# A change to a kernel

A Trainium2 kernel in raw Bass. Each change is traced through the code before it is run; then its result is given, and at the end why.

## The inputs

From the reference program:

~~~python
D_MODEL = 1024
BATCH = 1
SEQ = 1024
DEPTH = 1
CTX_LEN = 256
GRID_W = 64
GDN_HEADS = 4
GDN_DK = 128
GDN_DV = 128
GDN_CONV = 5
GDN_CHUNK = 64
DIFF_HEADS = 4
DIFF_DK = 64
DIFF_DV = 2 * DIFF_DK
Q_BLOCK = 128
ROPE_THETA = 10000.0
D_MIX = GDN_HEADS * GDN_DV + DIFF_HEADS * DIFF_DV
GDN_QK = GDN_HEADS * GDN_DK
GDN_QKV = 2 * GDN_QK + GDN_HEADS * GDN_DV
GDN_Z = GDN_HEADS * GDN_DV
GDN_GATES = 2 * GDN_HEADS
GDN_COLS = GDN_QKV + GDN_Z + 2 * GDN_GATES
DIFF_QK = DIFF_HEADS * 2 * DIFF_DK
DIFF_COLS = 2 * DIFF_QK + DIFF_HEADS * DIFF_DV
IN_COLS = GDN_COLS + DIFF_COLS
MOE_GROUPS = 4
EXPERTS_PER_GROUP = 8
N_EXPERTS = MOE_GROUPS * EXPERTS_PER_GROUP
TOPK_IN_GROUP = 2
D_EXPERT = 512
EXPERT_BLOCK = 128
LN_EPS = 1e-5
NORM_EPS = 1e-6
kernel_name = 'hybrid_gdn_diffattn_hmoe_block'
~~~

The reference program's inputs, by name, type and shape:

~~~text
x: float32 [1, 1024, 1024]
c: float32 [1, 1024]
ctx: float32 [1, 256, 1024]
c_ctx: float32 [1024]
w_ada: float32 [1, 1024, 6144]
b_ada: float32 [1, 6144]
w_in: float32 [1, 1024, 3600]
conv_w: float32 [1, 5, 1536]
gdn_a_log: float32 [1, 2, 4]
gdn_dt_bias: float32 [1, 2, 4]
gdn_norm_w: float32 [1, 128]
diff_lambda: float32 [1, 4, 64]
diff_norm_w: float32 [1, 128]
w_out: float32 [1, 1024, 1024]
ln1_g: float32 [1, 1024]
ln1_b: float32 [1, 1024]
w_router_group: float32 [1, 1024, 4]
b_router_group: float32 [1, 4]
w_router_expert: float32 [1, 1024, 32]
b_router_expert: float32 [1, 32]
w_expert_gate: float32 [1, 32, 1024, 512]
w_expert_up: float32 [1, 32, 1024, 512]
w_expert_down: float32 [1, 32, 512, 1024]
ln2_g: float32 [1, 1024]
ln2_b: float32 [1, 1024]
~~~

## The kernel

This version passes the check below. Parts that the changes do not touch are left out, as marked.

~~~python
import math
from contextlib import ExitStack, contextmanager
import numpy as np
import concourse.bass as bass
from concourse import mybir
F32 = mybir.dt.float32
I32 = mybir.dt.int32
F32R = mybir.dt.float32r
ALU = mybir.AluOpType
ACT = mybir.ActivationFunctionType
AX = mybir.AxisListType.X
P = 128
D = 1024
KD = D // P
SEQ, CTX = 1024, 256
TL, TC = SEQ // P, CTX // P
TT = TL + TC
TOK = SEQ + CTX
H = 4
HD = H * P
DK = 64
NC = 512
CONV = 5
NMOD = 6 * D
NG, NE, EG = 4, 32, 8
DE = 512
SUB = 32
SUBS = P // SUB
# ... lines 29 to 35 left out
HOT = 229312 - 4 * 4 * KD * DE
ALPHA = 2.0 ** 0.25
LN_EPS, NORM_EPS = 1e-5, 1e-6
LAM_INIT = 0.8 - 0.6 * math.exp(0.0)
GDN_GATES_AT = 4 * HD
DIFF_AT = GDN_GATES_AT + 16
TAIL_AT = [DIFF_AT + HD, DIFF_AT, DIFF_AT + 2 * HD, 3 * HD]
BIG = 1.0e30
GATE_KINDS = 5
G_DECAY, G_NEGC, G_EGC, G_ETOT, G_TAIL = range(GATE_KINDS)
LEVELS32 = 5
class Link:
    def __init__(self, eng, sem):
        self.eng, self.sem, self.base, self.n = eng, sem, 0, 0
# ... lines 50 to 63 left out
        self.base, self.n = start + count * per, 0
class Machine:
    def __init__(self, nc, dram):
        self.nc, self.dram = nc, dram
        self.top, self.limit = 16512, 229312
        self.high = 229312 - 4 * (H * TOK + TT * HD + TT * 16)
        self.psum = nc.alloc_psum_tensor("psum", [P, 8 * NC], F32)
        self.keep = {}
    def sb(self, name, shape, dt=F32):
        size = 4 * int(np.prod(shape[1:]))
        t = self.nc.alloc_sbuf_tensor_at(name, shape, dt, offset=self.top)
        self.top += -(-size // 32) * 32
        assert self.top <= self.limit, f"{name} ends at {self.top}"
        return t
    def bank(self, b, n=NC, at=0):
        return self.psum[:, b * NC + at:b * NC + at + n]
    def sem(self, name, lasting=False):
        s = self.nc.alloc_semaphore(name)
        if not lasting:
            self.phase_sems.append(s)
        return s
    def scratch(self, name, shape, dt=F32):
        self.dram[name] = self.nc.dram_tensor(name, shape, dt, kind="Internal").ap()
# ... lines 87 to 89 left out
        last = nc.tensor.matmul(out, a, b, start=(first and n == 0), stop=(final and n == 2))
# ... lines 91 to 97 left out
def layer_norm_stats(nc, dve, link, st, mv, src, plain=False):
    for c in range(2):
        last = nc.vector.bn_stats(st[:, c, :], src[:, c * NC:(c + 1) * NC])
    link(last, plain=plain)
    link(nc.vector.bn_aggr(mv[:, :], st[:, :, :].rearrange("p a b -> p (a b)")))
GROUPS = 3
GW = NMOD // GROUPS
PIECE = GW // 4
class Modulation:
    def __init__(self, m, g, bank, ring, part):
        self.m, self.g, self.bank, self.ring, self.part = m, g, bank, ring, part
        self.loaded = [m.sem(f"ada_loaded{g}_{u}") for u in range(len(ring))]
        self.product, self.kept, self.turned, self.cols_kept = (
            m.sem(f"ada_{n}{g}") for n in ("product", "kept", "turned", "cols_kept"))
        self.w = m.dram["w_ada"].rearrange("(k p) (g n) -> g k p n", p=P, n=GW)
    def load(self, sp, k):
        u, n = k % len(self.ring), k // len(self.ring)
        if n:
            sp.wait_ge(self.product, k - len(self.ring) + 1)
        sp.dma_start(self.ring[u][:, :], self.w[self.g, k]).then_inc(self.loaded[u], 16)
# ... lines 118 to 128 left out
    def turn(self, pe, chunks, banks):
        m = self.m
        pe.wait_ge(self.kept, 1)
        for j in range(4):
            for c in chunks:
                at = 32 * c
                last = m.nc.tensor.matmul(m.bank(banks[c], 2, 2 * j), self.part[at:at + 32, j * P:(j + 1) * P],
                                          m.keep["ident"][at:at + 32, at:at + 2], start=True, stop=True, tile_position=(at, 0))
        last.then_inc(self.turned, 1)
# ... lines 138 to 146 left out
        here = self.m.keep["modT"][:, scale * KD:(scale + 1) * KD, :]
# ... lines 148 to 154 left out
    m.keep.update(mask=mask, modT=modT, ident=mask[:, 0, :], ones=mask[:, 1, :], tri=[mask[:, 2, :], mask[:, 3, :]],
                  before=mask[:, 4, :], neg=[mask[:, 5, :], mask[:, 6, :]])
    m.keep.update(small=small, eps_ln=small[:, 68:69], eps_norm=small[:, 69:70])
    ident = m.keep["ident"]
    m.scratch("mod_rows", [6, D])
    m.keep["G"] = m.sb("G", [P, 2, TT, GATE_KINDS, H])
    m.base = m.top
# ... lines 162 to 166 left out
    xt = [nc.alloc_sbuf_tensor_at(f"xt{t}", [P, D], F32, offset=at + 4 * D * t) for t in range(TT)]
# ... lines 168 to 171 left out
    part = m.sb("ada_part", [P, PIECE])
# ... lines 173 to 176 left out
    st = m.sb("ln_st", [P, 2, 6])
    mv = [m.sb(f"ln_mv{u}", [P, 2]) for u in range(TT)]
    sd = [m.sb(f"ln_sd{u}", [P, 1]) for u in range(TT)]
# ... lines 180 to 182 left out
    loaded = [m.sem(f"x_loaded{u}") for u in range(TT)]
    stats, std, shifted, normed, turned = (m.sem("x_" + n) for n in ("stats", "std", "shifted", "normed", "turned"))
    low_kept, high_kept, headed, by_act, rested = (m.sem("x_" + n) for n in ("low_kept", "high_kept", "headed", "by_act", "rested"))
    own = m.sem("x_dve_link")
# ... lines 187 to 198 left out
            def load(t):
                sp.dma_start(xt[t][:, :], x[t]).then_inc(loaded[t], 16)
# ... lines 201 to 220 left out
            def deviation(t):
                act.wait_ge(stats, t + 1)
                nc.scalar.activation(sd[t][:, :], mv[t][:, 1:2], ACT.Sqrt, bias=m.keep["eps_ln"]).then_inc(std, 1)
            def norm(t):
                act.wait_ge(shifted, t + 1)
                nc.scalar.activation(xt[t][:, :], xt[t][:, :], ACT.Identity, scale=sd[t][:, :], bias=nb[t][:, :]).then_inc(normed, 1)
            def keep(t):
                act.wait_ge(turned, t + 1)
                nc.scalar.activation(kept_x(t, True), turned_x(t, True), ACT.Copy).then_inc(low_kept, 1)
# ... lines 230 to 253 left out
            def turn(t):
                pe.wait_ge(normed, t + 1)
                if t >= 3:
                    pe.wait_ge(low_kept, t - 2)
                    pe.wait_ge(high_kept, t - 2)
                for k in range(KD):
                    last = nc.tensor.transpose(turned_x(t, k < LOW_K)[:, k % LOW_K, :], xt[t][:, k * P:(k + 1) * P], ident)
                last.then_inc(turned, 1)
# ... lines 262 to 291 left out
            def keep(t):
                dve.wait_ge(turned, t + 1)
                nc.vector.tensor_copy(kept_x(t, False), turned_x(t, False)).then_inc(high_kept, 1)
# ... lines 295 to 328 left out
    m.top = m.after_hT
# ... lines 330 to 343 left out
    at, loaded = TAIL_AT[g], m.keep["wt_loaded"][g % 2]
# ... lines 345 to 348 left out
CH = 4
EARLY_ITEMS = 3
FIRST_TILES = [*range(TL, TT), *range(TL)]
def delta_inputs(m):
    nc, d, ident, hT_head, hT_rest = (m.nc, m.dram, m.keep["ident"], m.keep["hT_head"], m.keep["hT_rest"])
# ... lines 354 to 361 left out
    top = m.top
# ... lines 363 to 378 left out
    sd = m.sb("ssd", [P, TT])
# ... lines 380 to 384 left out
    turned, kept, summed, rooted = m.sem("c_turned"), m.sem("c_kept"), m.sem("c_summed"), m.sem("c_rooted")
    normed, returned, rekept = m.sem("c_normed"), m.sem("c_returned"), m.sem("c_rekept")
    own = m.sem("c_dve_link")
    PARTS = 3 * H
    QK = 2 * H
# ... lines 390 to 419 left out
                    pool.dma_start(d["qT" if c < H else "kT"][h], back[:, 0:tiles(c) * P]).then_inc(ch_stored, 16)
# ... lines 421 to 435 left out
            def turn(c):
                pe.wait_ge(silued, c + 1)
                pe.wait_ge(kept, c)
                for t in range(tiles(c)):
                    at = t * P + (gap if t >= TL else 0)
                    last = nc.tensor.transpose(m.psum[:, 3 * NC + t * P:3 * NC + (t + 1) * P],
                                               act_out[c % 2][:, at:at + P], ident)
                last.then_inc(turned, 1)
# ... lines 444 to 571 left out
    m.top = top
def token_inputs(m):
    nc, d, ident = m.nc, m.dram, m.keep["ident"]
    hT, wt, wt_rest = (m.keep["hT_head"], m.keep["hT_rest"]), m.keep["wt"], m.keep["wt_rest"]
    top, m.limit = m.top, m.high
# ... lines 577 to 587 left out
    stage = m.sb("d_stage", [P, HD])
# ... lines 589 to 598 left out
    g_loaded, g_own, folded, softened, gated, sums, rows_kept, rows_stored_, tailed, exped, exped_e, decayed = (
        m.sem("dg_" + n) for n in ("loaded", "own", "folded", "softened", "gated", "sums", "rows_kept", "rows_stored", "tailed", "exped",
                                   "exped_e", "decayed"))
# ... lines 602 to 607 left out
    read, roped, turned, turned_kept = (m.sem("d_" + n) for n in ("read", "roped", "turned", "turned_kept"))
    proj, headed, split = (m.keep["d_" + n] for n in ("proj", "headed", "split"))
    kept, stored = m.sem("d_kept"), m.sem("d_stored")
# ... lines 611 to 616 left out
    rows_stored, scaled = [m.sem(f"ada_rows_stored{g}") for g in range(2)], m.sem("ada_scaled")
    ADA_ITEMS = [[3, 3, 4, 5, 5, 6, 7, 8], [*range(10, 18)]]
    SHIFTS, SCALES = {2: 7, 3: 4}, {0: 5, 1: 6}
    own = m.sem("d_dve_link")
    stores = [(Q, t) for t in range(TL)] + [(Z, t) for t in range(TL)]
    def gate(k, r):
        return gates[:, :, :].rearrange("p t (k r h) -> p t k r h", k=2, r=2)[:, :, k, r, :]
# ... lines 624 to 737 left out
            def turn(n, g, t):
                pe.wait_ge(roped, n + 1)
                if n >= 2:
                    pe.wait_ge(turned_kept, n - 1)
                for h in range(H):
                    last = nc.tensor.transpose(m.bank(5 + n % 2, P, h * P), rc[:, h * P:(h + 1) * P], ident)
                last.then_inc(turned, 1)
                if n == ADA_ITEMS[1][0]:
                    ada[0].turn(pe, (2, 3), SHIFTS)
# ... lines 747 to 889 left out
    m.top = top
class Events:
    def __init__(self, m, label, names_of, lasting=False):
        self.names_of = names_of
        self.sems = [m.sem(f"{label}_{way}", lasting=lasting) for way in ("forward", "reverse")]
# ... lines 895 to 897 left out
        assert name in self.names_of(s)
# ... lines 899 to 904 left out
class DeltaAhead:
    def __init__(self, m):
        nc, base = m.nc, m.keep["wt_at"]
# ... lines 908 to 924 left out
    def load_k(self, sp, r, s):
        here = slice(self.tile(r, s) * P, (self.tile(r, s) + 1) * P)
# ... lines 927 to 932 left out
    def decay(self, act, r, s):
        self.pool_row.wait(act, "RM", r, s)
        for h in range(H):
            last = self.m.nc.scalar.activation(self.dec[r][:, h, :], self.rowb[r][s % 2][:, h, :], ACT.Exp,
                                               bias=self.m.keep["G"][:, r, s, G_DECAY, h:h + 1])
        self.act_front.done(last, "dec", r, s)
def delta_rule(m):
    nc, d = m.nc, m.dram
    G, ahead = m.keep["G"], m.keep["ahead"]
    m.top = m.base
    top = m.top
    R2 = range(2)
    m.scratch("o", [2, TT, P, HD])
    W = [P, H, P]
    Q = 4
    B32, B64 = P // Q, P // 2
    LAST = TT - 1
    def both(name, shape=W):
        return [m.sb(f"e_{name}{r}", shape) for r in R2]
    def ring(name, n, shape=W):
        return [[m.sb(f"e_{name}{r}{u}", shape) for u in range(n)] for r in R2]
# ... lines 954 to 960 stand in the diff
    Tc, TTc = ring("Tc", 2, [P, H, B32]), ring("TTc", 2, [P, H, B32])
    am = ring("am", 2, [P, LEVELS32, H, B32])
    T64, p64 = both("T64", [P, H, B64]), both("p64", [P, H, B64])
    A, B, C, Sb = (lambda r: r), (lambda r: 2 + r), (lambda r: 4 + r), (lambda r: 6 + r)
# ... lines 965 to 971 stand in the diff
        def of(s):
            return [n for n in always.split() if (n not in out.split() or with_out(s)) and (n not in last.split() or s < LAST)
                    and (n not in first.split() or s > 0)]
        return of
# ... lines 976 to 1009 left out
    def for_both(stage, s, least=0, most=LAST):
# ... lines 1011 to 1014 left out
    with nc.Block() as block:
        @block.sync
        def _(sp):
# ... lines 1018 to 1021 left out
            def load_kq(r, s):
# ... lines 1023 to 1025 left out
                here = slice(tile(r, s) * P, (tile(r, s) + 1) * P)
                for src, dst in ((d["kT"], kT), (d["qT"], qT))[:1 + with_out(s)]:
                    sp.dma_start(dst[r][s % 3][:, :, :], src[:, :, here].rearrange("h p n -> p h n")).then_inc(kq_loaded[r][s % 3], 16)
            def load_v(r, s):
                ago(dve_scan, sp, "R", r, s, 2)
                src = d["v"][tile(r, s)].rearrange("p (h n) -> p h n", h=H)
                sp.dma_start(vt[r][s % 2][:, :, :], src).then_inc(v_loaded[r][s % 2], 16)
            def load_k(r, s):
                ago(pe_scan, sp, "KV", r, s, 2)
                src = d["k"][tile(r, s)].rearrange("p (h n) -> p h n", h=H)
# ... lines 1036 to 1042 left out
            for n in ROUNDS:
# ... lines 1044 to 1052 left out
                for r, name in enumerate(("X4", "P5")):
                    if 0 <= n + 1 <= LAST:
                        after(name, 1, n)
                        load_v(r, n + 1)
                for r, name in enumerate(("Y5", "P6")):
# ... lines 1058 to 1065 stand in the diff
            def RM(r, s):
                ahead.mask_row(pool, r, s)
# ... lines 1068 to 1102 left out
        def _(pe):
# ... lines 1104 to 1139 left out
            def left(lv):
# ... lines 1141 to 1293 left out
        def _(dve):
# ... lines 1295 to 1366 left out
            for n in ROUNDS:
# ... lines 1368 to 1375 left out
                for_both(attn_, n + 1, TC)
                for_both(doubled(4), n)
                for_both(X5, n)
# ... lines 1379 to 1384 stand in the diff
    m.top = m.base
    m.keep["lg"] = m.sb("lg", [P, TL, NG + NE])
    m.keep["rb"] = m.sb("r_bias", [P, NG + NE])
    m.keep["ids"] = m.sb("r_ids", [P, TL])
    m.after = m.top
    w_out = m.keep["w_out"] = m.sb("w_out", [P, KD, D])
    nw = m.sb("nw", [P, 2])
    rep_mod = m.keep["rep_mod"] = m.sb("rep_mod", [P, D])
# ... lines 1393 to 1395 left out
    nw_ready = m.sem("nw_ready")
    w_scaled = m.sem("w_scaled")
    top = m.top
    m.scratch("od", [TL, P, HD])
    SC = float(DK) ** -0.5
    lamr = m.sb("lamr", [P, 4, DK])
# ... lines 1402 to 1408 stand in the diff
    mx = [[m.sb(f"f_mx{p}{c}", [P, 3]) for c in range(2)] for p in range(2)]
    rs = [[m.sb(f"f_rs{p}{c}", [P, 2]) for c in range(2)] for p in range(2)]
# ... lines 1411 to 1424 stand in the diff
        return m.psum[:, 3 * c * NC + a:3 * c * NC + z]
    with nc.Block() as block:
        @block.sync
# ... lines 1428 to 1442 stand in the diff
                             (rep_ln[:, :, :], d["rep_ln"].rearrange("p (w n) -> p w n", w=4)[:, 0:2, :]),
                             (w_route[:, :, :], d["w_route"].rearrange("(k p) n -> p k n", p=P))):
                sp.dma_start(dst, src).then_inc(w_loaded, 16)
            for t in range(TL):
# ... lines 1447 to 1462 stand in the diff
            def score(n, piece):
                t, h = divmod(n, H)
                if piece == 0:
                    if h == 0:
                        pe.wait_ge(q_loaded[t % 2], 16 * (t // 2) + 16)
# ... lines 1468 to 1473 left out
                for c in range(2):
                    rows = slice(c * DK, (c + 1) * DK)
                    last = nc.tensor.matmul(scores(c, key, key + w), qT[t % 2][rows, h, :], dkT[rows, h, key:key + w], start=True, stop=True)
                    if piece != 1:
                        last.then_inc((first_scored if piece == 0 else scored)[c], 1)
            def turn(n, g):
                t0, w = GROUPS[g]
                if g == 0:
                    pe.wait_ge(mixed, n + 1)
                pe.wait_ge(kept, 3 * n + g)
                for t in range(t0, t0 + w):
                    last = nc.tensor.transpose(m.bank(6, P, (t - t0) * P), A[n % 2][:, t * P:(t + 1) * P], ident)
                last.then_inc(turned, 1)
            def apply(n, g):
# ... lines 1488 to 1491 left out
                pe.wait_ge(kept, 3 * n + g + 1)
# ... lines 1493 to 1495 left out
                if g == 2:
                    last.then_inc(summed, 1)
            for n in range(-1, HEADS + 2):
                ends_tile = n >= H + 1 and (n - 2) % H == H - 1
# ... lines 1500 to 1505 stand in the diff
                    turn(n - 1, 0)
                if n + 1 < HEADS:
# ... lines 1508 to 1512 left out
                if 0 <= n - 1 < HEADS:
                    apply(n - 1, 0)
                    turn(n - 1, 2)
# ... lines 1516 to 1523 stand in the diff
                                     scale=SC, accum_out=rs[n % 2][c][:, part:part + 1]).then_inc(done, 1)
            def keep(n, g):
                t0, w = GROUPS[g]
                act.wait_ge(turned, 3 * n + g + 1)
                nc.scalar.activation(AT[n % 2][:, t0:t0 + w, :].rearrange("p t n -> p (t n)"), m.bank(6, w * P), ACT.Copy
                                     ).then_inc(kept, 1)
            for n in range(-1, HEADS + 2):
# ... lines 1531 to 1535 left out
                if n + 1 < HEADS:
# ... lines 1537 to 1554 stand in the diff
            def rest_max(n, c):
                x = mx[n % 2][c]
                dve.wait_ge(scored[c], n + 1)
                link(nc.vector.tensor_reduce(x[:, 1:2], scores(c, NC, TOK), AX, ALU.max))
                nc.vector.tensor_scalar(x[:, 2:3], x[:, 0:1], x[:, 1:2], -SC, ALU.max, ALU.mult).then_inc(maxed[c], 1)
            def mix(n):
                u, h, (r0, s1), x = n // H % 2, n % H, rs[n % 2], cf[n % 2][:, :]
                if n >= 2:
                    dve.wait_ge(turned, 3 * (n - 1))
# ... lines 1564 to 1571 left out
            def keep_tile(t):
                u = t % 2
                dve.wait_ge(summed, H * t + H)
                if t >= 2:
                    dve.wait_ge(stored[u], 16 * (t // 2))
                nc.vector.tensor_tensor(ob[u][:, :, :], m.bank(7).rearrange("p (h n) -> p h n", h=H),
                                        r1[u][:, :].unsqueeze(2).to_broadcast([P, H, P]), ALU.mult).then_inc(tile_kept, 1)
            for n in range(-1, HEADS + 2):
# ... lines 1580 to 1583 left out
                    keep_tile((n - 2) // H)
# ... lines 1585 to 1592 stand in the diff
    m.limit = HOT
    raw = m.keep["raw"] = {"hidden": nc.alloc_sbuf_tensor_at("raw_hidden", [P, 2, 2, KD, DE], F32, offset=HOT)}
    first_loaded = m.keep["first_loaded"] = [m.sem(f"first_hidden_loaded{e}", lasting=True) for e in range(2)]
    lg, w_out, rep_mod, rep_ln, w_route = (m.keep[n] for n in ("lg", "w_out", "rep_mod", "rep_ln", "w_route"))
    m.scratch("x1", [TL, P, D])
    m.scratch("xn2", [SEQ, D])
# ... lines 1599 to 1640 stand in the diff
                sp.dma_start(d["x1"][t], x1[t % 2][:, :]).then_inc(x1_stored[t % 2], 16)
# ... lines 1642 to 1652 stand in the diff
            sp.wait_ge(small_loaded, 32)
        @block.gpsimd
# ... lines 1655 to 1691 stand in the diff
                    act.wait_ge(routed, t - 1)
                for k in range(KD):
                    last = nc.scalar.activation(h2T[t % 2][:, k, :], m.bank(4 + k // 4)[:, k % 4 * P:(k % 4 + 1) * P], ACT.Identity,
                                                scale=modT[:, 4 * KD + k, 0:1], bias=modT[:, 3 * KD + k, 0:1])
                last.then_inc(x_kept, 1)
# ... lines 1697 to 1730 stand in the diff
                link(nc.vector.reciprocal(sd[0][u][:, :], sd[0][u][:, :]))
                link(nc.vector.tensor_scalar(x1[u][:, :], x1[u][:, :], mv[0][u][:, 0:1], sd[0][u][:, :], ALU.subtract, ALU.mult))
                link(tt(x1[u][:, :], x1[u][:, :], rep_ln[:, 0, :], ALU.mult))
                tt(x1[u][:, :], x1[u][:, :], rep_ln[:, 1, :], ALU.add).then_inc(shaped, 1)
                dve.wait_ge(shaped, t + 1)
                layer_norm_stats(nc, dve, link, st, mv[1][u], x1[u])
                dve.sem_inc(stats[1], 1)
            def norm_again(t):
                u = t % 2
                dve.wait_ge(std[1], t + 1)
                link(nc.vector.reciprocal(sd[1][u][:, :], sd[1][u][:, :]))
                if t >= 2:
                    dve.wait_ge(x_turned, t - 1)
# ... lines 1744 to 1768 stand in the diff
                    pe.wait_ge(x_kept, t)
                for k in range(KD):
                    last = nc.tensor.transpose(m.psum[:, 4 * NC + k * P:4 * NC + (k + 1) * P], xn[t % 2][:, k * P:(k + 1) * P], ident)
                last.then_inc(x_turned, 1)
            def route(t):
                pe.wait_ge(x_kept, t + 1)
                if t:
                    pe.wait_ge(lg_kept, t)
# ... lines 1777 to 1783 stand in the diff
    e = sp.value_load(plan[0:1, bass.ds(place + PLAN_EXPERT, 1)], min_val=0, max_val=NE - 1)
    for n, dst in (("gate", raw["hidden"][:, u, 0, :, :]), ("up", raw["hidden"][:, u, 1, :, :]), ("down", raw["down"][:, u, :, :])):
        if copied:
            part = "down" if n == "down" else "hidden"
            sp.wait_ge(copied[part], (place - 1) * CHUNKS[part])
        src = m.dram[f"w_{n}"].rearrange("e (k p) n -> e p k n", p=P)
        sp.dma_start(dst, one(src, e).rearrange("e p k n -> (e p) k n")).then_inc(loaded[n][u], 16)
CHUNKS = {"hidden": KD, "down": DE // P}
def routing(m):
    nc, d, small, ones, before, lg = m.nc, m.dram, m.keep["small"], m.keep["ones"], m.keep["before"], m.keep["lg"]
    gate = m.keep["gate"] = m.sb("gate", [P, 2, TL])
# ... lines 1795 to 1800 left out
    m.keep["raw_loaded"] = {n: [m.sem(f"w_{n}_loaded{u}", lasting=True) for u in range(2)] for n in ("gate", "up", "down")}
# ... lines 1802 to 1806 left out
    top = m.top
# ... lines 1808 to 1822 left out
    base = m.sb("r_base", [P, NE])
# ... lines 1824 to 1826 left out
    listed, turned = m.sem("r_listed"), m.sem("r_turned")
# ... lines 1828 to 1842 left out
    with nc.Block() as block:
# ... lines 1844 to 1853 left out
        def _(dve):
            link = Link(dve, dve_did)
            tt, ts, red = nc.vector.tensor_tensor, nc.vector.tensor_scalar, nc.vector.tensor_reduce
            stt = nc.vector.scalar_tensor_tensor
# ... lines 1858 to 1989 left out
                last = nc.tensor.matmul(m.psum[0:1, (3 + n) * NC:(3 + n) * NC + P], lists[:, n:n + 1], m.keep["ident"], start=True, stop=True)
            last.then_inc(turned, 1)
    m.top = top
def experts(m):
    nc, d, ident, modT, plan, ranks, tok = (m.nc, m.dram, *(m.keep[n] for n in ("ident", "modT", "plan", "ranks", "tok")))
    raw, loads = m.keep["raw"], m.keep["raw_loaded"]
    top = m.top
    m.scratch("yb", [QUADS * P, D])
    KE, WIDE = DE // P, D // SUBS
# ... lines 1999 to 2005 left out
    yo = [m.sb(f"i_y{u}", [P, SUBS, WIDE]) for u in U2]
# ... lines 2007 to 2013 left out
    stored = [m.sem(f"i_stored{u}") for u in U2]
    x_turned = [m.sem(f"i_x_turned{u}") for u in U2]
    x_kept = [m.sem(f"i_x_kept{u}") for u in U2]
# ... lines 2017 to 2065 left out
            def turn_x(i, u):
                pe.wait_ge(gathered[u], 16 * i + 16)
                pe.wait_ge(x_kept[1 - u], i + u)
                for k in range(KD):
                    last = nc.tensor.transpose(m.bank(k // 4)[:, k % 4 * P:(k % 4 + 1) * P], xg[u][:, k * P:(k + 1) * P], ident)
                last.then_inc(x_turned[u], 1)
# ... lines 2072 to 2122 left out
            def gate(b, s):
                act.wait_ge(used["hidden"], b * KD + KD)
                act.wait_ge(mixed, b)
                nc.scalar.activation(hs[:, :], hidden_bank(s)[:, 0:P], ACT.Silu).then_inc(silued, 1)
# ... lines 2127 to 2171 left out
            def mix(b, s):
                dve.wait_ge(silued, b + 1)
                nc.vector.tensor_tensor(hh[s % 2][:, :], hs[:, :], hidden_bank(s)[:, P:2 * P], ALU.mult).then_inc(mixed, 1)
# ... lines 2175 to 2194 left out
    m.top = top
def combine(m):
    nc, d, gate, row, ident = m.nc, m.dram, m.keep["gate"], m.keep["row"], m.keep["ident"]
    m.top, m.limit = m.after_rows, 229312
    rep_ln = m.sb("j_rep_ln", [P, 2, D])
    x1, y1, y2, acc = ([m.sb(f"j_{n}{t}", [P, D]) for t in range(TL)] for n in ("x1", "y1", "y2", "acc"))
    by_gate, by_alpha = m.sb("j_by_gate", [P, 2, TL, P]), m.sb("j_by_alpha", [P, P])
    st = m.sb("j_st", [P, 2, 6])
    mv, sd, nb = ([m.sb(f"j_{n}{u}", [P, k]) for u in range(2)] for n, k in (("mv", 2), ("sd", 1), ("nb", 1)))
    rows_loaded = m.sem("j_rows_loaded")
    loaded, gathered, stored = ([m.sem(f"j_{n}{t}") for t in range(TL)] for n in ("loaded", "gathered", "stored"))
    diagonal, summed, std, shifted, normed, ready, own = (
        m.sem("j_" + n) for n in ("diagonal", "summed", "std", "shifted", "normed", "ready", "dve_link"))
    stats = m.sem("j_stats")
# ... lines 2209 to 2215 left out
            def load(t):
                sp.dma_start(x1[t][:, :], d["x1"][t]).then_inc(loaded[t], 16)
# ... lines 2218 to 2283 left out
            def deviation(t):
                act.wait_ge(stats, t + 1)
                nc.scalar.activation(sd[t % 2][:, :], mv[t % 2][:, 1:2], ACT.Sqrt, bias=m.keep["eps_ln"]).then_inc(std, 1)
            def norm(t):
                u = t % 2
                act.wait_ge(shifted, t + 1)
                nc.scalar.activation(acc[t][:, :], sums(t), ACT.Identity, scale=sd[u][:, :], bias=nb[u][:, :]).then_inc(normed, 1)
# ... lines 2291 to 2365 left out
    dram = {}
    for name, a in arrays.items():
        a = arrays[name] = np.ascontiguousarray(a)
        dram[name] = nc.dram_tensor("in_" + name, a.shape, mybir.dt.from_np(a.dtype), kind="ExternalInput").ap()
# ... lines 2370 to 2373 left out
~~~

## The check

Each version is built for the chip and then run in the instruction-level simulator with its race detector on. The run must end, and the outputs must be finite and agree with the reference within bounds. A version can fail by a data race, a semaphore race, a deadlock, NaN or inf, wrong values, a read of memory that it has not written, or a refusal by the build. The simulator fills memory that was never written with NaN and refuses most reads of bytes that still belong to an earlier tile. The race detector takes semaphore waits and drains, with what follows from them, as order. Queue order serves between TensorE's matmuls and transposes, except in the row-tile case below; on another engine it does not order a compute instruction's write after an earlier compute instruction's read, whatever the distance. It also counts as data races, when nothing orders them, two engines on one PSUM bank and 32-partition quadrant, reads included; two matmuls from different row tiles of one tiling mode into one bank and quadrant; and two Pool instructions in which different Q7 cores both read or both write the same 16 partitions, the cores being counted from each operand's start partition. A wait on an engine's compute instruction covers its earlier compute instructions. Most reads of SBUF or PSUM bytes last written under another tensor's name are refused, padding included.

## Change 1, to the kernel above

~~~diff
--- before.py
+++ after.py
@@ -954,7 +954,10 @@
     kT, rowb, dec, compact = ahead.kT, ahead.rowb, ahead.dec, ahead.compact
     qT = ring("qT", 3)
     kt, vt, at, TTf, attn = (ring(n, 2) for n in ("k", "v", "at", "TT", "attn"))
-    R, vn, vn2, osb, S, Sx = (both(n) for n in ("R", "vn", "vn2", "o", "S", "Sx"))
+    R, vn, vn2, S, Sx = (both(n) for n in ("R", "vn", "vn2", "S", "Sx"))
+    osb = [nc.alloc_sbuf_tensor_at(f"e_o{r}", W, F32, offset=m.high - 4 * H * P * (4 - r)) for r in R2]
+    next_q = m.keep["next_q"] = [nc.alloc_sbuf_tensor_at(f"f_qT{u}", W, F32, offset=m.high - 4 * H * P * (2 - u)) for u in R2]
+    next_loaded = m.keep["next_q_loaded"] = [m.sem(f"f_q_loaded{u}", lasting=True) for u in R2]
     assert m.top <= m.keep["wt_at"][0]
     m.top = m.keep["wt_at"][3]
     Ac, pc = both("Ac", [P, H, B32]), both("pc", [P, H, B32])
@@ -965,7 +968,8 @@
     compact_loaded, kq_loaded, row_loaded = ahead.compact_loaded, ahead.kq_loaded, ahead.row_loaded
     zeroed, own = m.sem("e_zeroed"), m.sem("e_dve_link")
     k_loaded, v_loaded = ([[m.sem(f"e_{n}_loaded{r}{u}") for u in R2] for r in R2] for n in ("k", "v"))
-    stored = [m.sem(f"o_stored{r}") for r in R2]
+    stored = m.keep["o_stored"] = [m.sem(f"o_stored{r}", lasting=True) for r in R2]
+    assert m.top <= m.high - 4 * 4 * H * P
     def with_out(s):
         return s >= TC
     def names(always, out="", last="", first=""):
@@ -1058,8 +1062,9 @@
                     if 0 <= n + 1 <= LAST - 1:
                         after(name, 1, n)
                         load_k(r, n + 1)
-            for r in R2:
-                sp.wait_ge(stored[r], 16 * (TT - TC))
+                if n == LAST - 1:
+                    for u in R2:
+                        sp.dma_start(next_q[u][:, :, :], d["dqT"][u].rearrange("p (h n) -> p h n", h=H)).then_inc(next_loaded[u], 16)
         @block.gpsimd
         def _(pool):
             tt = nc.gpsimd.tensor_tensor
@@ -1379,6 +1384,67 @@
                 for_both(R_, n)
                 for_both(TT_, n)
     m.top = top
+class HeadOutputs:
+    def __init__(self, m):
+        self.m = m
+        self.of, self.orv, self.z = ([m.sb(f"g_{n}{u}", [P, HD]) for u in range(2)] for n in ("of", "or", "z"))
+        self.Y = [m.sb(f"g_Y{u}", [P, 2 * H, P]) for u in range(2)]
+        self.sq = m.sb("g_sq", [P, 2 * H, P])
+        self.ms = [m.sb(f"g_ms{u}", [P, 2 * H]) for u in range(2)]
+        self.yT = [m.sb(f"g_yT{u}", [P, KD, P]) for u in range(2)]
+        self.loaded = [m.sem(f"g_loaded{u}", lasting=True) for u in range(2)]
+        self.own = m.sem("g_mix_link", lasting=True)
+        self.joined, self.rooted, self.normed, self.turned, self.kept, self.summed = (
+            m.sem("g_" + n, lasting=True) for n in ("joined", "rooted", "normed", "turned", "kept", "summed"))
+        self.linked = 0
+    def load(self, sp, t):
+        d, u = self.m.dram, t % 2
+        if t >= 2:
+            sp.wait_ge(self.kept, t - 1)
+        for dst, src in ((self.of[u][:, :], d["o"][0, t + TC]), (self.orv[u][:, :], d["o"][1, TT - 1 - t]), (self.z[u][:, :], d["z"][t]),
+                         (self.Y[u][:, H:, :].rearrange("p h n -> p (h n)"), d["od"][t])):
+            sp.dma_start(dst, src).then_inc(self.loaded[u], 16)
+    def first_heads(self, t):
+        return self.Y[t % 2][:, 0:H, :].rearrange("p h n -> p (h n)")
+    def join(self, dve, t):
+        u = t % 2
+        dve.wait_ge(self.loaded[u], 64 * (t // 2) + 64)
+        self.m.nc.vector.tensor_tensor(self.first_heads(t), self.of[u][:, :], self.orv[u][:, :], ALU.add).then_inc(self.joined, 1)
+    def squares(self, act, t, a, z):
+        act.wait_ge(self.joined, t + 1)
+        act.wait_ge(self.summed, t)
+        for h in range(a, z):
+            last = self.m.nc.scalar.activation(self.sq[:, h, :], self.Y[t % 2][:, h, :], ACT.Square, accum_out=self.ms[t % 2][:, h:h + 1])
+        if z == 2 * H:
+            last.then_inc(self.summed, 1)
+    def root(self, act, t):
+        ms = self.ms[t % 2][:, :]
+        act.wait_ge(self.summed, t + 1)
+        self.m.nc.scalar.activation(ms, ms, ACT.Sqrt, bias=self.m.keep["eps_norm"], scale=1.0 / P).then_inc(self.rooted, 1)
+    def mix(self, dve, t):
+        u, tt = t % 2, self.m.nc.vector.tensor_tensor
+        link = Link(dve, self.own)
+        link.base = self.linked
+        dve.wait_ge(self.rooted, t + 1)
+        link(self.m.nc.vector.reciprocal(self.ms[u][:, :], self.ms[u][:, :]))
+        tt(self.first_heads(t), self.first_heads(t), self.z[u][:, :], ALU.mult)
+        link(tt(self.Y[u][:, H:, :], self.Y[u][:, H:, :], self.ms[u][:, H:].unsqueeze(2).to_broadcast([P, H, P]), ALU.mult))
+        self.linked += link.n
+        tt(self.Y[u][:, 0:H, :], self.Y[u][:, 0:H, :], self.ms[u][:, 0:H].unsqueeze(2).to_broadcast([P, H, P]), ALU.mult).then_inc(self.normed, 1)
+    def turn(self, pe, t):
+        m = self.m
+        pe.wait_ge(self.normed, t + 1)
+        if t:
+            pe.wait_ge(self.kept, t)
+        for k in range(KD):
+            last = m.nc.tensor.transpose(m.psum[:, k * P:(k + 1) * P], self.Y[t % 2][:, k, :], m.keep["ident"])
+        last.then_inc(self.turned, 1)
+    def keep(self, act, t):
+        act.wait_ge(self.turned, t + 1)
+        for g in range(2):
+            last = self.m.nc.scalar.activation(self.yT[t % 2][:, g * H:(g + 1) * H, :].rearrange("p k n -> p (k n)"), self.m.bank(g),
+                                               ACT.Copy, scale=self.m.keep["nw"][:, g:g + 1])
+        last.then_inc(self.kept, 1)
 def attention(m):
     nc, d, ident = m.nc, m.dram, m.keep["ident"]
     dkT, dv = m.keep["dkT"], m.keep["dv"]
@@ -1402,7 +1468,7 @@
     lprod = m.sb("lprod", [P, 2, DK])
     lsum = m.sb("lsum", [P, 2])
     nlam = m.sb("nlam", [P, 1])
-    qT = [m.sb(f"f_qT{u}", [P, H, P]) for u in range(2)]
+    qT, q_loaded = m.keep["next_q"], m.keep["next_q_loaded"]
     E = [[m.sb(f"f_E{p}{c}", [P, TOK]) for c in range(2)] for p in range(2)]
     A = [m.sb(f"f_A{p}", [P, TOK]) for p in range(2)]
     AT = [m.sb(f"f_AT{p}", [P, TT, P]) for p in range(2)]
@@ -1411,14 +1477,17 @@
     cf = [m.sb(f"f_cf{p}", [P, 1]) for p in range(2)]
     r1 = [m.sb(f"f_r1{u}", [P, H]) for u in range(2)]
     ob = [m.sb(f"f_o{u}", [P, H, P]) for u in range(2)]
+    m.keep["nw"] = nw
+    outputs = m.keep["outputs"] = HeadOutputs(m)
+    assert m.top <= HOT
     lam_loaded, dve_lam, act_lam = m.sem("lam_loaded"), m.sem("lam_dve"), m.sem("lam_act")
-    q_loaded = [m.sem(f"f_q_loaded{u}") for u in range(2)]
     stored = [m.sem(f"f_stored{u}") for u in range(2)]
     first_scored, scored, maxed = ([m.sem(f"f_{n}{c}") for c in range(2)] for n in ("first_scored", "scored", "maxed"))
     exped, first_exped, rest_exped = m.sem("f_exped0"), m.sem("f_first_exped1"), m.sem("f_rest_exped1")
     mixed, summed, tile_kept = m.sem("f_mixed"), m.sem("f_summed"), m.sem("f_tile_kept")
     turned, kept = m.sem("f_turned"), m.sem("f_kept")
     own = m.sem("f_dve_link")
+    JOINS, SQUARES = (20, 21), 21
     GROUPS = [(0, 4), (4, 4), (8, 2)]
     HEADS = TL * H
     def scores(c, a, z):
@@ -1428,15 +1497,14 @@
         def _(sp):
             sp.dma_start(lamr[:, :, :], d["rep_lambda"].rearrange("p (a n) -> p a n", n=DK)).then_inc(lam_loaded, 16)
             def load(t):
-                if t >= 2:
-                    sp.wait_ge(scored[0], H * (t - 1))
-                    sp.wait_ge(scored[1], H * (t - 1))
+                sp.wait_ge(scored[0], H * (t - 1))
+                sp.wait_ge(scored[1], H * (t - 1))
                 sp.dma_start(qT[t % 2][:, :, :], d["dqT"][t].rearrange("p (h n) -> p h n", h=H)).then_inc(q_loaded[t % 2], 16)
             def store(t):
                 sp.wait_ge(tile_kept, t + 1)
                 sp.dma_start(d["od"][t], ob[t % 2][:, :, :].rearrange("p h n -> p (h n)")).then_inc(stored[t % 2], 16)
-            load(0)
-            load(1)
+            for r in range(2):
+                sp.wait_ge(m.keep["o_stored"][r], 16 * TL)
             for dst, src in ((nw[:, :], d["norm_cols"]),
                              (w_out[:, :, :], d["w_out"].rearrange("(k p) n -> p k n", p=P)),
                              (rep_mod[:, :], d["mod_rows"][2:3, :].to_broadcast([P, D])),
@@ -1447,16 +1515,18 @@
                 if t + 2 < TL:
                     load(t + 2)
                 store(t)
+                if 2 <= t < 4:
+                    sp.wait_ge(stored[t - 2], 16)
+                    outputs.load(sp, t - 2)
             for u in range(2):
                 sp.wait_ge(stored[u], 16 * (TL // 2))
         @block.gpsimd
         def _(pool):
             pool.wait_ge(w_loaded, 80)
             nc.gpsimd.tensor_scalar(nw[:, 1:2], nw[:, 1:2], 1.0 - LAM_INIT, None, ALU.mult).then_inc(nw_ready, 1)
-            pool.wait_ge(nw_ready, 1)
             for k in range(KD):
                 w = w_out[:, k, :]
-                nc.gpsimd.tensor_scalar(w, w, nw[:, k // H:k // H + 1], None, ALU.mult).then_inc(w_scaled, 1)
+                nc.gpsimd.tensor_tensor(w, w, rep_mod[:, :], ALU.mult).then_inc(w_scaled, 1)
             pool.wait_ge(w_scaled, KD)
         @block.tensor
         def _(pe):
@@ -1500,6 +1570,8 @@
                 if n + 1 < HEADS:
                     score(n + 1, 0)
                     score(n + 1, 1)
+                if n == HEADS + 1:
+                    outputs.turn(pe, 0)
                 if ends_tile:
                     apply(n - 2, 2)
                 if 0 <= n - 1 < HEADS:
@@ -1516,8 +1588,6 @@
                     apply(n - 1, 1)
         @block.scalar
         def _(act):
-            act.wait_ge(dve_lam, 2)
-            nc.scalar.activation(lsum[:, :], lsum[:, :], ACT.Exp).then_inc(act_lam, 1)
             def exp(n, c, a, z, part, done):
                 act.wait_ge(maxed[c], n + 1)
                 nc.scalar.activation(E[n % 2][c][:, a:z], scores(c, a, z), ACT.Exp, bias=mx[n % 2][c][:, 2:3],
@@ -1537,18 +1607,31 @@
                     exp(n + 1, 0, 0, TOK, 0, exped)
                     exp(n + 1, 1, 0, NC, 0, first_exped)
                     exp(n + 1, 1, NC, TOK, 1, rest_exped)
+                if n == -1:
+                    act.wait_ge(dve_lam, 2)
+                    nc.scalar.activation(lsum[:, :], lsum[:, :], ACT.Exp).then_inc(act_lam, 1)
+                if 0 <= n - SQUARES < 8:
+                    t, part = divmod(n - SQUARES, 4)
+                    outputs.squares(act, t, 2 * part, 2 * part + 2)
+                elif n == SQUARES + 8:
+                    outputs.root(act, 0)
+                    outputs.root(act, 1)
+            act.wait_ge(nw_ready, 1)
+            outputs.keep(act, 0)
         @block.vector
         def _(dve):
             link = Link(dve, own)
-            dve.wait_ge(lam_loaded, 16)
-            for w in range(2):
-                last = nc.vector.tensor_tensor(lprod[:, w, :], lamr[:, 2 * w, :], lamr[:, 2 * w + 1, :], ALU.mult)
-            last.then_inc(dve_lam, 1)
-            dve.wait_ge(dve_lam, 1)
-            nc.vector.tensor_reduce(lsum[:, :], lprod[:, :, :], AX, ALU.add).then_inc(dve_lam, 1)
-            dve.wait_ge(act_lam, 1)
-            link(nc.vector.tensor_tensor(nlam[:, :], lsum[:, 1:2], lsum[:, 0:1], ALU.subtract))
-            link(nc.vector.tensor_scalar(nlam[:, :], nlam[:, :], -LAM_INIT, None, ALU.add))
+            def sum_lambda():
+                dve.wait_ge(lam_loaded, 16)
+                for w in range(2):
+                    last = nc.vector.tensor_tensor(lprod[:, w, :], lamr[:, 2 * w, :], lamr[:, 2 * w + 1, :], ALU.mult)
+                last.then_inc(dve_lam, 1)
+                dve.wait_ge(dve_lam, 1)
+                nc.vector.tensor_reduce(lsum[:, :], lprod[:, :, :], AX, ALU.add).then_inc(dve_lam, 1)
+            def join_lambda():
+                dve.wait_ge(act_lam, 1)
+                link(nc.vector.tensor_tensor(nlam[:, :], lsum[:, 1:2], lsum[:, 0:1], ALU.subtract))
+                link(nc.vector.tensor_scalar(nlam[:, :], nlam[:, :], -LAM_INIT, None, ALU.add))
             def first_max(n, c):
                 dve.wait_ge(first_scored[c], n + 1)
                 nc.vector.tensor_reduce(mx[n % 2][c][:, 0:1], scores(c, 0, NC), AX, ALU.max)
@@ -1585,8 +1668,16 @@
                 if n + 1 < HEADS:
                     rest_max(n + 1, 0)
                     rest_max(n + 1, 1)
+                if n == -1:
+                    sum_lambda()
+                if n == 0:
+                    join_lambda()
                 if 0 <= n < HEADS:
                     mix(n)
+                if n in JOINS:
+                    outputs.join(dve, JOINS.index(n))
+                if n >= HEADS:
+                    outputs.mix(dve, n - HEADS)
     m.top = top
 def mixed_output(m):
     nc, d, ident, modT = m.nc, m.dram, m.keep["ident"], m.keep["modT"]
@@ -1599,42 +1690,26 @@
     R2 = range(2)
     def twice(name, shape):
         return [m.sb(f"g_{name}{u}", shape) for u in R2]
-    of, orv, zt = (twice(n, [P, HD]) for n in ("of", "or", "z"))
-    Y = twice("Y", [P, 2 * H, P])
-    sq = m.sb("g_sq", [P, 2 * H, P])
-    ms = twice("ms", [P, 2 * H])
-    yT, h2T = (twice(n, [P, KD, P]) for n in ("yT", "h2T"))
-    yo, xt, x1, xn = (twice(n, [P, D]) for n in ("yo", "xt", "x1", "xn"))
+    outputs = m.keep["outputs"]
+    yT = outputs.yT
+    h2T = twice("h2T", [P, KD, P])
+    xt, x1, xn = (twice(n, [P, D]) for n in ("xt", "x1", "xn"))
     st = m.sb("g_st", [P, 2, 6])
     mv, sd = ([twice(f"{n}{w}", [P, k]) for w in R2] for n, k in (("mv", 2), ("sd", 1)))
-    loaded, x_loaded, x1_stored, xn_stored = ([m.sem(f"g_{n}{u}") for u in R2] for n in ("loaded", "x_loaded", "x1_stored", "xn_stored"))
-    joined, rooted, normed, turned, kept = (m.sem("g_" + n) for n in ("joined", "rooted", "normed", "turned", "kept"))
-    summed = m.sem("g_summed")
-    projected, left, scaled = (m.sem("g_" + n) for n in ("projected", "left", "scaled"))
+    x_loaded, x1_stored, xn_stored = ([m.sem(f"g_{n}{u}") for u in R2] for n in ("x_loaded", "x1_stored", "xn_stored"))
+    projected, taken = m.sem("g_projected"), m.sem("g_taken")
     stats, std = ([m.sem(f"g_{n}{w}") for w in R2] for n in ("stats", "std"))
-    added, shaped, x_normed, x_turned, x_kept, routed, lg_kept = (
-        m.sem("g_" + n) for n in ("added", "shaped", "x_normed", "x_turned", "x_kept", "routed", "lg_kept"))
+    shaped, x_normed, x_turned, x_kept, routed, lg_kept = (
+        m.sem("g_" + n) for n in ("shaped", "x_normed", "x_turned", "x_kept", "routed", "lg_kept"))
     small_loaded, order = m.sem("g_small_loaded"), m.sem("g_dve_link")
     x = d["tokens"].rearrange("(t p) n -> t p n", p=P)
     xn2 = d["xn2"].rearrange("(t p) n -> t p n", p=P)
-    def steps(*stages):
-        for t in range(-3, TL + 5):
-            for stage, lead in stages:
-                if 0 <= t + lead < TL:
-                    stage(t + lead)
     with nc.Block() as block:
         @block.sync
         def _(sp):
-            def load(t):
-                u = t % 2
-                if t >= 2:
-                    sp.wait_ge(kept, t - 1)
-                for dst, src in ((of[u][:, :], d["o"][0, t + TC]), (orv[u][:, :], d["o"][1, TT - 1 - t]), (zt[u][:, :], d["z"][t]),
-                                 (Y[u][:, H:, :].rearrange("p h n -> p (h n)"), d["od"][t])):
-                    sp.dma_start(dst, src).then_inc(loaded[u], 16)
             def load_x(t):
                 if t >= 2:
-                    sp.wait_ge(added, t - 1)
+                    sp.wait_ge(taken, 2 * t - 2)
                 sp.dma_start(xt[t % 2][:, :], x[t]).then_inc(x_loaded[t % 2], 16)
             def store_x1(t):
                 sp.wait_ge(shaped, t + 1)
@@ -1642,11 +1717,19 @@
             def store_xn(t):
                 sp.wait_ge(x_normed, t + 1)
                 sp.dma_start(xn2[t], xn[t % 2][:, :]).then_inc(xn_stored[t % 2], 16)
-            load(0)
-            load(1)
+            load_x(0)
             sp.dma_start(m.keep["ids"][:, :], d["ids"]).then_inc(small_loaded, 16)
             sp.dma_start(m.keep["rb"][:, :], d["rep_route"]).then_inc(small_loaded, 16)
-            steps((lambda t: load(t) if t >= 2 else None, 3), (load_x, 1), (store_x1, -2), (store_xn, -3))
+            for t in range(TL):
+                if t + 2 < TL:
+                    outputs.load(sp, t + 2)
+                if t + 1 < TL:
+                    load_x(t + 1)
+                if t:
+                    store_x1(t - 1)
+                    store_xn(t - 1)
+            store_x1(TL - 1)
+            store_xn(TL - 1)
             for u in R2:
                 sp.wait_ge(x1_stored[u], 16 * (TL // 2))
                 sp.wait_ge(xn_stored[u], 16 * (TL // 2))
@@ -1655,37 +1738,13 @@
         def _(pool):
             for e in R2:
                 for w, n in enumerate(("gate", "up")):
+                    pool.wait_ge(projected, 2 * (2 * e + w) + 1)
                     pool.dma_start(raw["hidden"][:, e, w, :, :], d[f"w_{n}"][e].rearrange("(k p) n -> p k n", p=P)).then_inc(first_loaded[e], 16)
-            for t in range(TL):
-                pool.wait_ge(left, 2 * t + 2)
-                y = yo[t % 2][:, :]
-                nc.gpsimd.tensor_tensor(y, y, rep_mod[:, :], ALU.mult).then_inc(scaled, 1)
         @block.scalar
         def _(act):
-            def gate(t):
-                u = t % 2
-                act.wait_ge(joined, t + 1)
-                for h in range(2 * H):
-                    last = nc.scalar.activation(sq[:, h, :], Y[u][:, h, :], ACT.Square, accum_out=ms[u][:, h:h + 1])
-                last.then_inc(summed, 1)
-                act.wait_ge(summed, t + 1)
-                nc.scalar.activation(ms[u][:, :], ms[u][:, :], ACT.Sqrt, bias=m.keep["eps_norm"], scale=1.0 / P).then_inc(rooted, 1)
-            def keep(t):
-                act.wait_ge(turned, t + 1)
-                if t >= 2:
-                    act.wait_ge(projected, 2 * t - 2)
-                nc.scalar.activation(yT[t % 2][:, :, :].rearrange("p k n -> p (k n)"), m.psum[:, 0:D], ACT.Copy).then_inc(kept, 1)
-            def leave(t):
-                for c in range(2):
-                    act.wait_ge(projected, 2 * t + c + 1)
-                    if t >= 2:
-                        act.wait_ge(added, t - 1)
-                    nc.scalar.activation(yo[t % 2][:, c * NC:(c + 1) * NC], m.bank(2 + c), ACT.Copy).then_inc(left, 1)
-            def deviation(w):
-                def stage(t):
-                    act.wait_ge(stats[w], t + 1)
-                    nc.scalar.activation(sd[w][t % 2][:, :], mv[w][t % 2][:, 1:2], ACT.Sqrt, bias=m.keep["eps_ln"]).then_inc(std[w], 1)
-                return stage
+            def deviation(w, t):
+                act.wait_ge(stats[w], t + 1)
+                nc.scalar.activation(sd[w][t % 2][:, :], mv[w][t % 2][:, 1:2], ACT.Sqrt, bias=m.keep["eps_ln"]).then_inc(std[w], 1)
             def keep_x(t):
                 act.wait_ge(x_turned, t + 1)
                 if t >= 2:
@@ -1697,34 +1756,39 @@
             def keep_logits(t):
                 act.wait_ge(routed, t + 1)
                 nc.scalar.activation(lg[:, t, :], m.bank(6, NG + NE), ACT.Copy).then_inc(lg_kept, 1)
-            steps((keep, 1), (keep_logits, -5), (deviation(1), -2), (deviation(0), -1), (gate, 2), (keep_x, -4), (leave, 0))
+            def gate(t):
+                if t < TL:
+                    outputs.squares(act, t, 0, 2 * H)
+                    outputs.root(act, t)
+            gate(2)
+            outputs.keep(act, 1)
+            for t in range(TL):
+                deviation(0, t)
+                deviation(1, t)
+                if t:
+                    keep_logits(t - 1)
+                gate(t + 3)
+                if t + 2 < TL:
+                    outputs.keep(act, t + 2)
+                keep_x(t)
+            keep_logits(TL - 1)
         @block.vector
         def _(dve):
             link = Link(dve, order)
             tt, stt = nc.vector.tensor_tensor, nc.vector.scalar_tensor_tensor
-            def first_heads(u):
-                return Y[u][:, 0:H, :].rearrange("p h n -> p (h n)")
-            def join(t):
-                u = t % 2
-                dve.wait_ge(loaded[u], 64 * (t // 2) + 64)
-                tt(first_heads(u), of[u][:, :], orv[u][:, :], ALU.add).then_inc(joined, 1)
-            def mix(t):
-                u = t % 2
-                dve.wait_ge(rooted, t + 1)
-                link(nc.vector.reciprocal(ms[u][:, :], ms[u][:, :]))
-                tt(first_heads(u), first_heads(u), zt[u][:, :], ALU.mult)
-                link(tt(Y[u][:, H:, :], Y[u][:, H:, :], ms[u][:, H:].unsqueeze(2).to_broadcast([P, H, P]), ALU.mult))
-                tt(Y[u][:, 0:H, :], Y[u][:, 0:H, :], ms[u][:, 0:H].unsqueeze(2).to_broadcast([P, H, P]), ALU.mult).then_inc(normed, 1)
             def add(t):
                 u = t % 2
-                dve.wait_ge(scaled, t + 1)
                 dve.wait_ge(x_loaded[u], 16 * (t // 2) + 16)
                 if t >= 2:
                     dve.wait_ge(x1_stored[u], 16 * (t // 2))
-                stt(x1[u][:, :], xt[u][:, :], ALPHA, yo[u][:, :], ALU.mult, ALU.add).then_inc(added, 1)
-                dve.wait_ge(added, t + 1)
-                layer_norm_stats(nc, dve, link, st, mv[0][u], x1[u])
-                dve.sem_inc(stats[0], 1)
+                for c in range(2):
+                    here = slice(c * NC, (c + 1) * NC)
+                    dve.wait_ge(projected, 2 * t + c + 1)
+                    stt(x1[u][:, here], xt[u][:, here], ALPHA, m.bank(2 + c), ALU.mult, ALU.add).then_inc(taken, 1)
+                    dve.wait_ge(taken, 2 * t + c + 1)
+                    last = nc.vector.bn_stats(st[:, c, :], x1[u][:, here])
+                link(last)
+                nc.vector.bn_aggr(mv[0][u][:, :], st[:, :, :].rearrange("p a b -> p (a b)")).then_inc(stats[0], 1)
             def norm(t):
                 u = t % 2
                 dve.wait_ge(std[0], t + 1)
@@ -1744,25 +1808,25 @@
                     dve.wait_ge(xn_stored[u], 16 * (t // 2))
                 link(nc.vector.tensor_scalar(xn[u][:, :], x1[u][:, :], mv[1][u][:, 0:1], sd[1][u][:, :], ALU.subtract, ALU.mult))
                 dve.sem_inc(x_normed, 1)
-            steps((norm_again, -3), (norm, -2), (add, -1), (mix, 2), (join, 3))
+            outputs.join(dve, 2)
+            for t in range(TL):
+                add(t)
+                norm(t)
+                norm_again(t)
+                if t + 2 < TL:
+                    outputs.mix(dve, t + 2)
+                if t + 3 < TL:
+                    outputs.join(dve, t + 3)
         @block.tensor
         def _(pe):
-            def turn(t):
-                pe.wait_ge(normed, t + 1)
+            def project(t, c):
+                pe.wait_ge(outputs.kept, t + 1)
                 if t:
-                    pe.wait_ge(kept, t)
+                    pe.wait_ge(taken, 2 * t - 1 + c)
                 for k in range(KD):
-                    last = nc.tensor.transpose(m.psum[:, k * P:(k + 1) * P], Y[t % 2][:, k, :], ident)
-                last.then_inc(turned, 1)
-            def project(t):
-                pe.wait_ge(kept, t + 1)
-                for c in range(2):
-                    if t:
-                        pe.wait_ge(left, 2 * t - 1 + c)
-                    for k in range(KD):
-                        last = nc.tensor.matmul(m.bank(2 + c), yT[t % 2][:, k, :], w_out[:, k, c * NC:(c + 1) * NC],
-                                                start=(k == 0), stop=(k == KD - 1))
-                    last.then_inc(projected, 1)
+                    last = nc.tensor.matmul(m.bank(2 + c), yT[t % 2][:, k, :], w_out[:, k, c * NC:(c + 1) * NC],
+                                            start=(k == 0), stop=(k == KD - 1))
+                last.then_inc(projected, 1)
             def turn_x(t):
                 pe.wait_ge(x_normed, t + 1)
                 if t:
@@ -1777,7 +1841,18 @@
                 for k in range(KD):
                     last = nc.tensor.matmul(m.bank(6, NG + NE), h2T[t % 2][:, k, :], w_route[:, k, :], start=(k == 0), stop=(k == KD - 1))
                 last.then_inc(routed, 1)
-            steps((turn, 1), (project, 0), (route, -4), (turn_x, -3))
+            for t in range(TL):
+                project(t, 0)
+                if t >= 2:
+                    route(t - 2)
+                project(t, 1)
+                if t + 1 < TL:
+                    outputs.turn(pe, t + 1)
+                if t:
+                    turn_x(t - 1)
+            route(TL - 2)
+            turn_x(TL - 1)
+            route(TL - 1)
     m.top = m.after
 def load_expert(m, sp, place, u, copied=None):
     plan, raw, loaded = m.keep["plan"], m.keep["raw"], m.keep["raw_loaded"]
~~~

### Trace

1. Hunks in order.
- delta_rule: `osb` moves to fixed offsets `m.high - 8192` and `- 6144`; `next_q` is placed at `m.high - 4096` and `- 2048`; lasting semaphores are added for `next_q` and the o stores.
- delta_rule sp: the final store wait goes, and two `dqT` loads come at `n == LAST - 1`.
- New class `HeadOutputs`: tiles of/or/z/Y/sq/ms/yT, lasting semaphores, PSUM banks 0 and 1.
- attention: `qT` becomes `next_q`; the o wait moves here; `outputs.load` for tiles 0 and 1; Pool scales `w_out` by `rep_mod`, not `nw`; the lambda work moves into the head loop; joins, squares, root, mix, turn and keep are interleaved.
- mixed_output: `yo`, `left`, `scaled` and `added` go; `taken` comes; `add` reads banks 2 and 3; all queues are reordered; Pool loads wait on `projected`.

2. Space. `m.high` = 229312 − 41600 = 187712, so `osb` is 179520 to 183616 and `next_q` 183616 to 187712. The four do not overlap, and `assert m.top <= m.high - 4 * 4 * H * P` keeps other delta tiles below 179520. HOT is 163776, so attention tiles under `assert m.top <= HOT` miss them too. `wt_at` is left out, so the delta sum cannot be formed. For attention, roughly 70 KB up to `top`, 47 KB of f_ tiles and 32.8 KB of outputs give about 150,000, clear of HOT.

3. Do mixed_output's tiles overwrite `outputs`? Attention ends with `m.top = top`, so its bytes are reused. Before `HeadOutputs` come lamr 1024, lprod 512, E 20480, A 10240, AT 10240, ob 4096 and small ones: over 46,500. mixed_output's new tiles are h2T 8192, xt/x1/xn 24576 and some 320 of statistics, about 33,100. They end below `g_of0`.

4. `next_q`. Each load gives 16 on `next_loaded[u]`, which attention uses as `q_loaded`; `16 * (t // 2) + 16` is 16 for tiles 0 and 1. `load(t)` now runs only for t+2 >= 2, so dropping its condition is harmless: load(2) waits scored >= 4. The stores of `dqT` are in left-out lines of an earlier phase.

5. The o stores may outlive delta's block. In attention sp waits `16 * TL` = 128 on each lasting semaphore before any `outputs.load`; TT − TC = 8 agrees. Nothing in attention writes the `osb` bytes.

6. Attention sp at t=2: `sp.wait_ge(stored[t - 2], 16)` stands after `store(2)`, which uses the same semaphore. Could increments from store 2 meet it? `keep_tile(2)` waits `stored[0]` >= 16 before it increments `tile_kept` to 3, and store(2) waits for 3. Store 0 has landed before store 2 issues. t=3 repeats this on `stored[1]`.

7. Lambda. DVE at n=-1: rest_max(0), then sum_lambda, giving dve_lam 2. ACT at n=-1: exp(0), wait dve_lam 2, Exp, act_lam. DVE at n=0: rest_max(1), then join_lambda, then mix(0). exp(0) needs only maxed, so no cycle forms; nlam is linked before mix.

8. Joins and squares. Join(0) at n=20 waits loaded[0] >= 64, four DMAs. They follow store(2), whose keep_tile(2) is near n=13, so they do not depend on later DVE work. Squares take n=21..24 for t=0 and 25..28 for t=1, with joined >= 1 and >= 2. Join waited for Y's upper half as well, so ACT's read of all eight heads is covered. `summed` >= 1 orders the reuse of `sq`; both roots at n=29 find summed >= 2.

9. `outputs.mix` at n=32 and 33 uses `link.base = self.linked`, 0 then 2 then 4, matching two links each on a lasting semaphore. The first-half product is followed by the linked second-half product, whose wait covers it before the last product reads it.

10. PSUM: `outputs.turn(pe, 0)` at n=33 writes banks 0 and 1, which held scores. Are exp(31) and the maxima done? It waits normed >= 1, from DVE at n=32, after mix(31), which consumes head 31's exponentials; mix's exact waits are among left-out lines, but PE has also waited mixed >= 32 in turn(31, 0). ACT's keep(0) follows turned >= 1. The concurrent apply(31, 2) and DVE read use bank 7, so no bank is shared.

11. Values. Was `w_out[k] * nw[:, k // H]`, with the result times `rep_mod`. Now yT group g, four chunks, is scaled by `nw[:, g]` per partition and `w_out` columns by `rep_mod`: the same product. `w_loaded` 80 is five DMAs and includes rep_mod. ACT waits `nw_ready` before reading `nw`, and Pool got there after the DMA. Pool's operands are all SBUF.

12. mixed_output startup. DVE join(2) needs load(2), needing kept >= 1, already met by attention. ACT gate(2) then keep(1), needing PE turn(1), which follows project(0,·) with kept >= 1; normed >= 2 came from n=33. No cycle.

13. Middle trip. ACT t=3: keep_logits(2) needs routed 3, issued at PE t=4 after project(4,0), which needs kept >= 5 (keep(4), ACT t=2) and taken >= 7 (add(3)); route(2) needs x_kept >= 3, from ACT t=2, and lg_kept 2. gate(6) needs join(6), DVE t=3, needing load(6), sp t=4, kept >= 5: met. keep(5) needs turn(5) at PE t=4, normed 6 from DVE t=3. Last trip: keep_logits(6) needs route(6), after turn_x(6); keep_x(6) is behind it. keep_x(7) then gets turn_x(7), and route(7) follows.

14. Dropped wait: keep formerly waited `projected` before overwriting yT. keep(2) now waits turned >= 3; PE issues turn(2) after project(0,·) and project(1,·), and the Trainium skill's TensorE page says MATMULs complete in program order. So yT[0] is free.

15. `add`: the stt takes one PSUM input, within the PSUM page's limit of one tensor input from PSUM. `taken` orders each bn_stats, the link covers both, and bn_aggr's release through stats[0], ACT and std[0] precedes the next write of `st`. project(t,c) waits taken 2t−1+c before refilling its bank; load_x(t) waits 2t−2. x1 reuse waits x1_stored, as before.

16. Pool's raw loads wait projected 1, 3, 5, 7, all reachable; they land at HOT and above, where no live tile remains.

17. Weighing: no fault is found. The riskiest access is the transpose into banks 0 and 1 at attention's tail; `pe.wait_ge(self.normed, t + 1)`, behind head 31's mix, closes it. What remains is delta's unseen space and the left-out waits. The forecast is a pass.

Verdict before the run: it passes the check (chance of passing: 84 in 100).

### Result

The version passed the check. It also gave the right result on a Trainium2 chip.

## Why change 1 passed

A near version was refused by the build:

~~~text
ValueError: I-11003: Engine Pool is invalid for TensorScalarPtr instruction. Must be DVE. A scalar_tensor_tensor runs only on the Vector engine (DVE), and the compiler refuses the program. Use nc.vector.scalar_tensor_tensor
  line 2442, in kernel: program(nc, dram)
  line 2371, in program: phase(m)
  line 1519, in attention: @block.gpsimd
  line 1526, in _: nc.gpsimd.scalar_tensor_tensor(w, w, nw[:, k // H:k // H + 1], rep_mod[:, :], ALU.mult, ALU.mult).then_inc(w_scaled, 1)
~~~

From that version to this one:

~~~diff
--- before.py
+++ after.py
@@ -1442,5 +1442,8 @@
     def keep(self, act, t):
         act.wait_ge(self.turned, t + 1)
-        self.m.nc.scalar.activation(self.yT[t % 2][:, :, :].rearrange("p k n -> p (k n)"), self.m.psum[:, 0:D], ACT.Copy).then_inc(self.kept, 1)
+        for g in range(2):
+            last = self.m.nc.scalar.activation(self.yT[t % 2][:, g * H:(g + 1) * H, :].rearrange("p k n -> p (k n)"), self.m.bank(g),
+                                               ACT.Copy, scale=self.m.keep["nw"][:, g:g + 1])
+        last.then_inc(self.kept, 1)
 def attention(m):
     nc, d, ident = m.nc, m.dram, m.keep["ident"]
@@ -1475,4 +1478,5 @@
     r1 = [m.sb(f"f_r1{u}", [P, H]) for u in range(2)]
     ob = [m.sb(f"f_o{u}", [P, H, P]) for u in range(2)]
+    m.keep["nw"] = nw
     outputs = m.keep["outputs"] = HeadOutputs(m)
     assert m.top <= HOT
@@ -1521,8 +1525,7 @@
             pool.wait_ge(w_loaded, 80)
             nc.gpsimd.tensor_scalar(nw[:, 1:2], nw[:, 1:2], 1.0 - LAM_INIT, None, ALU.mult).then_inc(nw_ready, 1)
-            pool.wait_ge(nw_ready, 1)
             for k in range(KD):
                 w = w_out[:, k, :]
-                nc.gpsimd.scalar_tensor_tensor(w, w, nw[:, k // H:k // H + 1], rep_mod[:, :], ALU.mult, ALU.mult).then_inc(w_scaled, 1)
+                nc.gpsimd.tensor_tensor(w, w, rep_mod[:, :], ALU.mult).then_inc(w_scaled, 1)
             pool.wait_ge(w_scaled, KD)
         @block.tensor
@@ -1614,4 +1617,5 @@
                     outputs.root(act, 0)
                     outputs.root(act, 1)
+            act.wait_ge(nw_ready, 1)
             outputs.keep(act, 0)
         @block.vector
~~~

The easiest place to break was folding two factors into `w_out` on Pool: a per-partition `nw` column and a full row `rep_mod`. The near version did both in `nc.gpsimd.scalar_tensor_tensor(w, w, nw[:, k // H:k // H + 1], rep_mod[:, :], ALU.mult, ALU.mult)`. The build refused it: a scalar_tensor_tensor "runs only on the Vector engine (DVE)". That rule comes from the message.

This version keeps only `nc.gpsimd.tensor_tensor(w, w, rep_mod[:, :], ALU.mult)` on Pool; the Trainium skill's GPSIMD page describes that instruction there. The other factor moves to the evacuation, `ACT.Copy, scale=self.m.keep["nw"][:, g:g + 1]`, a per-partition scale such as the ScalarE page allows. Group g covers chunks 4g to 4g+3, where `k // H` equals g. Those chunks index the contraction rows, so the product is unchanged.

The move gives ScalarE a new read of `nw`, whose second column Pool rewrites. `act.wait_ge(nw_ready, 1)` before `outputs.keep(act, 0)` orders it. Pool passed `w_loaded` at 80 first, five DMAs, so the first column is covered too. Pool no longer reads `nw` afterwards, so dropping its own wait is sound. `m.keep["nw"] = nw` carries a tile allocated before `top`, so mixed_output's tiles do not reuse it.

The trace in hindsight. Step 11 came nearest to deciding it: it matched the factors and found the `nw_ready` wait, but said only that "Pool's operands are all SBUF" and never asked whether Pool may run the instruction. Step 17 ranked the transposes into banks 0 and 1 highest, while the near version fell on the engine rule. Steps 2, 4 and 10 left the delta space sum, the `dqT` stores and mix's waits to unprinted lines; the build and the clean run settle these for this version.

To carry over. When a change merges two multiplications into one instruction or splits them again, check that the opcode exists on the chosen engine, and that semaphore waits or drains, with what follows from them, order the read of any factor moved to another engine after its writer.
